# Gated causal-window pooling mixer with output projection, residual and layer norm

A Trainium2 kernel in Tile, and a series of changes to it. Each change is traced through the code, then its result is given.

The kernel first folds `wuT` with `wg` in `fold`, storing the combined weights in `wv_d`. For each half of the sequence, `up` then forms the gate and value projections as seven-product Strassen-style multiplications, applies the causal windows and stores the gated result in `g_d`. `down` multiplies that by `wo` in the same seven-product form, adds the scaled residual and normalises each row. Every product is three PE matmuls (`pair` cuts each into two half-row ones) on float32r high and low parts that ACT and DVE split. A planner, `Plan`, holds buffers in fixed rings, issues operations in dependency order and lets a ring slot be reused only after all users of its previous buffer have been issued; the tile framework adds the semaphores.

## The inputs

The reference program's inputs, by name, type and shape:

~~~text
x: float32 [1, 2048, 1024]
ln_g: float32 [1, 1024]
ln_b: float32 [1, 1024]
pool_w_in: float32 [1, 1024, 4096]
pool_w_grp: float32 [1, 4, 512, 512]
pool_scale: float32 [1, 2048]
pool_w_out: float32 [1, 2048, 1024]
nsa_w_in: float32 [0, 1024, 3632]
nsa_cmp_pos_k: float32 [0, 32, 64]
nsa_cmp_w1_k: float32 [0, 2048, 256]
nsa_cmp_w2_k: float32 [0, 256, 64]
nsa_cmp_pos_v: float32 [0, 32, 64]
nsa_cmp_w1_v: float32 [0, 2048, 256]
nsa_cmp_w2_v: float32 [0, 256, 64]
nsa_w_out: float32 [0, 1024, 1024]
~~~

## The kernel

This version passes the check below.

~~~python
from contextlib import ExitStack
import concourse.bass as bass
import concourse.tile as tile
from concourse import mybir
from concourse._compat import with_exitstack
F32 = mybir.dt.float32
F32R = mybir.dt.float32r
AF = mybir.ActivationFunctionType
OP = mybir.AluOpType
P = 128
S = 2048
D = 1024
DP = 2048
NG = 4
GC = DP // NG
WINDOWS = (2, 4, 8, 16)
ALPHA = 2.0 ** 0.25
EPS = 1e-5
HS = S // 2
KD = D // P
KC = GC // P
NT = DP // P
NP = NT // 2
B = 512
Q = B // 2
OFF = 16
WARM = 19
ORDER = (4, 5, 6, 7, 2, 3, 0, 1)
RIGHT = ((0, "v"), (1, "v"), (4, "z"), (4, "v"), (5, "z"), (5, "v"), (6, "z"), (6, "v"))
W2 = 5
RAW = 6
SCRATCH = 1024
A_SLOT = (0, 1, 6, 2, 3, 4, 5)
class Cell:
    def __init__(self, buf=None):
        self.buf, self.w, self.r = buf, [], []
class Buf:
    def __init__(self, ring, index):
        self.ring, self.index, self.cells, self.users, self.tile = ring, index, {}, [], None
    def __getitem__(self, key):
        if key not in self.cells:
            self.cells[key] = Cell(self)
        return self.cells[key]
class Ring:
    def __init__(self, plan, n, make):
        self.plan, self.n, self.make, self.bufs, self.made = plan, n, make, [], 0
    def take(self, make=None):
        b = Buf(self, len(self.bufs))
        b.make = make or self.make
        b.gate = Op(None, 0, None)
        b.gate.before = [o.gate for o in self.bufs[-1:]]
        if b.index >= self.n:
            b.gate.before += self.bufs[b.index - self.n].users
        b.gate.n = len(self.plan.ops)
        self.plan.ops.append(b.gate)
        self.bufs.append(b)
        return b
class Op:
    def __init__(self, eng, cost, run, size=0):
        self.eng, self.cost, self.run, self.size = eng, cost, run, size
        self.deps, self.succ, self.bufs, self.start, self.before = set(), [], [], None, []
DVE_FIX, DVE_COL = 0.155, 1.04e-3
ACT_FIX, ACT_COL = 0.21, 0.84e-3
MM3 = 0.68
ISSUE = 0.42
RATE = 0.33
LANDING = 2.0
AHEAD = 3.0
SEEN = {"PE": 0.35, "ACT": 0.15, "DVE": 0.15, "POOL": 0.25}
WAIT = 0.15
class Plan:
    def __init__(self):
        self.ops = []
    def add(self, eng, cost, run, R=(), W=(), size=0):
        op = Op(eng, cost, run, size)
        deps = set()
        for c in R:
            deps.update(c.w)
        for c in W:
            deps.update(c.w)
            deps.update(c.r)
        for c in (*R, *W):
            b = c.buf
            if b is not None and b not in op.bufs:
                op.bufs.append(b)
                op.before.append(b.gate)
                if b.index >= b.ring.n:
                    deps.update(b.ring.bufs[b.index - b.ring.n].users)
        for c in R:
            c.r.append(op)
        for c in W:
            c.w, c.r = [op], []
        for b in op.bufs:
            b.users.append(op)
        deps.discard(op)
        op.deps = {d for d in deps if not (d.eng == "PE" and eng == "PE")}
        op.n = len(self.ops)
        self.ops.append(op)
        return op
    def record(self):
        t = 12.0
        for o in self.ops:
            for d in o.deps:
                d.succ.append(o)
            o.then = []
            if o.eng == "PE":
                o.due = t
                t += o.cost
        for o in self.ops:
            for d in o.before:
                d.then.append(o)
            o.then += o.succ
        for o in reversed(self.ops):
            late = min((s.due for s in o.then), default=t + 10 + 1e-3 * o.n)
            if o.eng is None:
                o.due = late
                continue
            gone = LANDING + o.size / RATE / 1e3 if o.size else SEEN[o.eng if isinstance(o.eng, str) else "DVE"]
            late -= o.cost + gone
            o.due = min(o.due, late) if o.eng == "PE" else late
        self.ops = [o for o in self.ops if o.eng is not None]
        engines = ("PE", "ACT", "DVE", "POOL", "SP")
        free = {e: 0.0 for e in engines}
        ready = {e: [] for e in engines}
        pe = [o for o in self.ops if o.eng == "PE"]
        at, bus, done = 0, 0.0, 0
        left = {o: len(o.deps) for o in self.ops}
        est = {o: 0.0 for o in self.ops}
        gone = set()
        for o in self.ops:
            if not o.deps and o.eng != "PE":
                for e in ((o.eng,) if isinstance(o.eng, str) else o.eng):
                    ready[e].append(o)
        def takes(o):
            for b in o.bufs:
                if b.tile is None:
                    for i in range(b.ring.made, b.index + 1):
                        if i >= b.ring.n and any(u.start is None for u in b.ring.bufs[i - b.ring.n].users):
                            return False
            return True
        while done < len(self.ops):
            best = None
            for e in engines:
                if e == "PE":
                    can = [pe[at]] if at < len(pe) and left[pe[at]] == 0 else []
                else:
                    can = ready[e]
                can = [o for o in can if takes(o)]
                if not can:
                    continue
                first = min(max(free[e], est[o], bus - AHEAD if o.size else 0.0) for o in can)
                o = min((o for o in can if est[o] <= first + WAIT), key=lambda o: (o.due, o.n))
                start = max(free[e], est[o])
                if o.size:
                    start = max(start, bus - AHEAD)
                if best is None or start < best[0]:
                    best = (start, e, o)
            assert best is not None, "nothing can run"
            start, e, o = best
            if e == "PE":
                at += 1
            else:
                for r in ((o.eng,) if isinstance(o.eng, str) else o.eng):
                    ready[r].remove(o)
            for b in o.bufs:
                while b.tile is None:
                    r = b.ring
                    r.bufs[r.made].tile = r.bufs[r.made].make()
                    r.made += 1
            if isinstance(o.eng, str):
                o.run()
            else:
                o.run(e)
            free[e] = end = start + o.cost
            o.start = start
            if o.size:
                bus = max(bus, end) + o.size / RATE / 1e3
                end = bus + LANDING
            else:
                end += SEEN[e]
            done += 1
            for s in o.succ:
                est[s] = max(est[s], end)
                left[s] -= 1
                if left[s] == 0 and s.eng != "PE":
                    for r in ((s.eng,) if isinstance(s.eng, str) else s.eng):
                        ready[r].append(s)
        return max(free.values())
@with_exitstack
def pool_mixer_kernel(ctx: ExitStack, tc, x, xT, wuT, wz, wg, scale, wo, ln_g, ln_b, out):
    nc = tc.nc
    plan = Plan()
    const = ctx.enter_context(tc.tile_pool(name="const", bufs=1))
    xp = ctx.enter_context(tc.tile_pool(name="xp", bufs=KD // 2))
    wp = ctx.enter_context(tc.tile_pool(name="wp", bufs=W2))
    rp = ctx.enter_context(tc.tile_pool(name="rp", bufs=RAW))
    zp = ctx.enter_context(tc.tile_pool(name="zp", bufs=2))
    vp = ctx.enter_context(tc.tile_pool(name="vp", bufs=1))
    np_ = ctx.enter_context(tc.tile_pool(name="np", bufs=2))
    sm = ctx.enter_context(tc.tile_pool(name="sm", bufs=4))
    ps = ctx.enter_context(tc.tile_pool(name="ps", bufs=8, space=bass.MemoryType.PSUM))
    dr = ctx.enter_context(tc.tile_pool(name="dr", bufs=1, space=bass.MemoryType.DRAM))
    halo = const.tile([P, NT, OFF], F32, name="halo")
    sc = const.tile([P, NT], F32, name="sc")
    inv = const.tile([P, OFF], F32, name="inv")
    mhalf = const.tile([P, 1], F32, name="mhalf")
    gain = const.tile([P, D], F32, name="gain")
    shift = const.tile([P, D], F32, name="shift")
    wv_d = [dr.tile([P, 2, KD, P], F32, name=f"wv{p}") for p in range(NP)]
    g_d = [[dr.tile([P, 7, B], F32, name=f"g{h}_{p}") for p in range(NP)] for h in range(2)]
    wt_d = [dr.tile([P, 4, B], F32, name=f"wt{k}") for k in range(NP)]
    banks = Ring(plan, 8, lambda: ps.tile([P, B], F32, name="acc"))
    raws = Ring(plan, RAW, lambda: rp.tile([P, 2, B], F32, name="raw"))
    w2s = Ring(plan, W2, lambda: wp.tile([P, 2, 2, B], F32R, name="w2"))
    zr = Ring(plan, 2, lambda: zp.tile([P, 2, HS], F32, name="z"))
    vr = Ring(plan, 1, lambda: vp.tile([P, 2, OFF + HS], F32, name="v"))
    nr = Ring(plan, 2, lambda: np_.tile([P, OFF + HS], F32, name="n"))
    xhs = Ring(plan, KD // 2, lambda: xp.tile([P, 7, B], F32R, name="xh"))
    xls = Ring(plan, KD // 2, lambda: xp.tile([P, 7, B], F32R, name="xl"))
    mvs = Ring(plan, 4, lambda: sm.tile([P, 2], F32, name="mv"))
    rstds = Ring(plan, 4, lambda: sm.tile([P, 1], F32, name="rstd"))
    statss = Ring(plan, 8, lambda: sm.tile([P, 2, 6], F32, name="stats", bufs=8))
    cells = {}
    def cell(*key):
        return cells.setdefault(key, Cell())
    def f32(ap):
        return ap.bitcast(F32)
    def dve(cols, run, R, W):
        return plan.add("DVE", DVE_FIX + DVE_COL * cols, run, R, W)
    def act(cols, run, R, W):
        return plan.add("ACT", ACT_FIX + ACT_COL * cols, run, R, W)
    def dma(kb, run, R, W):
        return plan.add("SP", ISSUE, run, R, W, size=kb)
    def split(cols, hi, lo, src, R, H, L):
        act(cols, lambda: nc.scalar.activation(hi(), src(), AF.Copy), R, H)
        dve(cols, lambda: nc.vector.tensor_sub(lo(), src(), f32(hi())), [*R, *H], L)
    def mm3(o, a, b, first, last, R, W):
        def run():
            (ah, al), (bh, bl), acc = a(), b(), o()
            nc.tensor.matmul(acc, ah, bh, start=first, stop=False, skip_group_check=True)
            nc.tensor.matmul(acc, ah, bl, start=False, stop=False, skip_group_check=True)
            nc.tensor.matmul(acc, al, bh, start=False, stop=last, skip_group_check=True)
        plan.add("PE", MM3, run, R, W)
    SYNC = mybir.DependencyInfo(mybir.DependencyClass.Sync, mybir.DependencyReason.DATA)
    passed = {}
    def pair(banks2, lefts, right, swap, first, last, hand, R):
        def run():
            bh, bl = right()
            both = [(bank.tile, left()) for bank, left in zip(banks2, lefts)]
            gates = [passed.pop(bank, None) for bank in banks2]
            end = []
            for i, (x, y) in enumerate(((0, 0), (0, 1), (1, 0))):
                for half in range(2):
                    n = half ^ swap
                    acc, w = both[n]
                    rows = slice(half * P // 2, (half + 1) * P // 2)
                    ins = nc.tensor.matmul(acc, w[x][rows], (bh, bl)[y][rows], start=first and i == 0,
                                           stop=last and i == 2, skip_group_check=True,
                                           tile_position=(half * P // 2, 0)).ins
                    if i == 0 and gates[n]:
                        tc.add_manual_dep(ins, gates[n], SYNC, reason="bank")
                    if i == 2:
                        end.append(ins.name)
            if hand:
                gate = nc.gpsimd.nop().ins
                for name in end:
                    tc.add_manual_dep(gate, name, SYNC, reason="bank")
                for bank in banks2:
                    passed[bank] = gate.name
        plan.add("PE", MM3, run, R, [bank["d"] for bank in banks2])
    def sums(t, a11, a21, a12, a22, cols, C, T):
        dve(cols, lambda: nc.vector.scalar_tensor_tensor(t()[:, 0], a21(), -1.0, a22(), op0=OP.mult, op1=OP.subtract),
            [C[1], C[3]], [T[0]])
        dve(cols, lambda: nc.vector.scalar_tensor_tensor(t()[:, 1], t()[:, 0], -1.0, a11(),
                                                         op0=OP.mult, op1=OP.subtract), [T[0], C[0]], [T[1]])
        dve(cols, lambda: nc.vector.tensor_sub(t()[:, 2], a11(), a21()), [C[0], C[1]], [T[2]])
        dve(cols, lambda: nc.vector.tensor_sub(t()[:, 3], a12(), t()[:, 1]), [C[2], T[1]], [T[3]])
    accs, wgs = {}, {}
    def fold(g, c):
        if c == 0:
            accs[g] = [banks.take() for _ in range(KD)]
        acc = accs[g]
        if c % 2 == 0:
            rg, tg = raws.take(), w2s.take()
            wgs[g] = tg
            r0 = c * P
            fine = g == 0 and c == 0
            for i in range(2):
                dma(256, lambda i=i: nc.sync.dma_start(rg.tile[:, i], wg[g, r0 + i * P:r0 + (i + 1) * P, :]),
                    [], [rg[i]])
                if fine:
                    split(B, lambda i=i: tg.tile[:, 0, i], lambda i=i: tg.tile[:, 1, i], lambda i=i: rg.tile[:, i],
                          [rg[i]], [tg["h", i]], [tg["l", i]])
                if i == 0 and fine:
                    ru, tu = load_u(g, c)
            if not fine:
                split(2 * B, lambda: tg.tile[:, 0], lambda: tg.tile[:, 1], lambda: rg.tile, [rg[0], rg[1]],
                      [tg["h", 0], tg["h", 1]], [tg["l", 0], tg["l", 1]])
                ru, tu = load_u(g, c)
        else:
            ru, tu = load_u(g, c)
        tg, i = wgs[g], c % 2
        visits = [(b, m, t) for t in range(2) for b in range(2) for m in range(2)]
        if g == 0 and c == 0:
            visits.sort(key=lambda v: v[0])
        for b, m, t in visits:
            lefts = [lambda b=b, cols=slice(n * P, (n + 1) * P): (tu.tile[:, 0, b, cols], tu.tile[:, 1, b, cols])
                     for n in (m, m + 2)]
            pair([acc[4 * b + m], acc[4 * b + m + 2]], lefts, lambda: (tg.tile[:, 0, i], tg.tile[:, 1, i]), t ^ i,
                 c == 0 and t == 0, c == KC - 1 and t == 1, t == 0, [tu["h", b], tu["l", b], tg["h", i], tg["l", i]])
        if c < KC - 1:
            return
        for half in range(2):
            if g == NG - 1 and half == 1:
                e = vr.take(lambda: vp.tile([P, 2, 2, 4, P], F32, name="v"))
            else:
                e = zr.take(lambda: zp.tile([P, 2, 2, 4, P], F32, name="z"))
            for k in range(4):
                def ev(eng, k=k, e=e, half=half):
                    o = e.tile[:, :, :, k, :]
                    a = acc[half * 4 + k].tile.rearrange("p (q c i) -> p q c i", q=2, c=2)
                    if eng == "ACT":
                        nc.scalar.activation(o, a, AF.Copy)
                    else:
                        nc.vector.tensor_copy(o, a)
                plan.add(("ACT", "DVE"), 0.65, ev, [acc[half * 4 + k]["d"]], [e[k]])
            for q in range(2):
                p = 2 * g + q
                dma(512, lambda q=q, p=p, e=e, half=half: nc.sync.dma_start(wv_d[p][:, :, half * 4:half * 4 + 4, :],
                                                                            e.tile[:, q]),
                    [e[k] for k in range(4)], [cell("wv", p, half)])
    def load_u(g, c):
        ru, tu = raws.take(), w2s.take()
        r = g * GC + c * P
        fine = g == 0 and c == 0
        for b in range(2):
            dma(256, lambda b=b: nc.sync.dma_start(ru.tile[:, b], wuT[r:r + P, b * B:(b + 1) * B]), [], [ru[b]])
            if fine:
                split(B, lambda b=b: tu.tile[:, 0, b], lambda b=b: tu.tile[:, 1, b], lambda b=b: ru.tile[:, b],
                      [ru[b]], [tu["h", b]], [tu["l", b]])
        if not fine:
            split(2 * B, lambda: tu.tile[:, 0], lambda: tu.tile[:, 1], lambda: ru.tile, [ru[0], ru[1]],
                  [tu["h", 0], tu["h", 1]], [tu["l", 0], tu["l", 1]])
        return ru, tu
    xh, xl = {}, {}
    GROUP = (0, 1, 1, 3, 3, 3, 3)
    def x_job(h, k, half):
        ra, rs = nr.take(), nr.take()
        if half == 0:
            xh[h, k], xl[h, k] = xhs.take(), xls.take()
        H, L = xh[h, k], xl[h, k]
        cols = slice(half * Q, (half + 1) * Q)
        def blocks(b):
            return b.tile[:, :4 * Q].rearrange("p (a b) -> p a b", a=4)
        for a in range(2):
            kk = k + a * KD // 2
            src = xT[kk * P:(kk + 1) * P, h * HS:(h + 1) * HS].rearrange("p (a b) -> p a b", a=2)[:, :, cols]
            dma(256, lambda a=a, src=src: nc.sync.dma_start(blocks(ra)[:, 2 * a:2 * a + 2], src), [], [ra[a]])
        C = [ra[0], ra[0], ra[1], ra[1]]
        sums(lambda: blocks(rs), *[lambda i=i: blocks(ra)[:, i] for i in range(4)], Q, C, [rs[i] for i in range(4)])
        for to, frm, n, R in ((0, 0, 1, [ra[0]]), (1, 2, 2, [ra[1]]), (3, 0, 4, [rs[i] for i in range(4)])):
            src = rs if to == 3 else ra
            split(n * Q, lambda to=to, n=n: H.tile[:, to:to + n, cols], lambda to=to, n=n: L.tile[:, to:to + n, cols],
                  lambda src=src, frm=frm, n=n: blocks(src)[:, frm:frm + n], R, [H[to, half]], [L[to, half]])
    zs = {}
    def up(h, p, kind):
        e, o, t1, t2 = (raws.take() for _ in range(4))
        for c, b in enumerate((e, o)):
            if kind == "z":
                dma(512, lambda c=c, b=b: nc.sync.dma_start(b.tile.rearrange("p a b -> p (a b)"), wz[p, c]), [], [b["d"]])
            else:
                dma(512, lambda c=c, b=b: nc.sync.dma_start(b.tile.rearrange("p a b -> p (a b)"),
                                                            wv_d[p][:, c].rearrange("p k i -> p (k i)")),
                    [cell("wv", p, 0), cell("wv", p, 1)], [b["d"]])
        w = [w2s.take() for _ in range(4)]
        def sp(i, src, R, n=2):
            split(n * B, lambda: w[i].tile[:, 0, :n], lambda: w[i].tile[:, 1, :n], src, R, [w[i]["h"]], [w[i]["l"]])
        sp(0, lambda: e.tile, [e["d"]])
        dve(B, lambda: nc.vector.tensor_sub(t1.tile[:, 0], e.tile[:, 0], o.tile[:, 0]), [e["d"], o["d"]], [t1[0]])
        dve(B, lambda: nc.vector.tensor_add(t1.tile[:, 1], o.tile[:, 1], t1.tile[:, 0]), [o["d"], t1[0]], [t1[1]])
        sp(1, lambda: t1.tile, [t1[0], t1[1]])
        dve(B, lambda: nc.vector.tensor_sub(t2.tile[:, 0], o.tile[:, 1], o.tile[:, 0]), [o["d"]], [t2[0]])
        dve(B, lambda: nc.vector.tensor_sub(t2.tile[:, 1], e.tile[:, 1], t1.tile[:, 1]), [e["d"], t1[1]], [t2[1]])
        sp(2, lambda: t2.tile, [t2[0], t2[1]])
        sp(3, lambda: o.tile[:, 1:2], [o["d"]], 1)
        acc = {b: banks.take() for b in "YVX"}
        if kind == "z":
            zs[p] = me = zr.take()
            off = 0
        else:
            me = vr.take()
            off = OFF
            if h == 0:
                plan.add("POOL", 0.2, lambda: nc.gpsimd.memset(me.tile[:, :, :OFF], 0.0), [], [me["o"]])
            else:
                plan.add("POOL", 0.3, lambda: nc.gpsimd.tensor_copy(me.tile[:, :, :OFF], halo[:, 2 * p:2 * p + 2, :]),
                         [cell("halo", p)], [me["o"]])
        fin = AF.Silu if kind == "z" else AF.Copy
        def dest(c, half):
            return me.tile[:, c, off + half * B:off + (half + 1) * B]
        def product(j, b, i, n, start):
            slot = A_SLOT[j - 1]
            for k in range(4):
                cols = slice(k * P, (k + 1) * P)
                H, L = xh[h, k], xl[h, k]
                mm3(lambda: acc[b].tile, lambda cols=cols: (w[i].tile[:, 0, n, cols], w[i].tile[:, 1, n, cols]),
                    lambda H=H, L=L: (H.tile[:, slot], L.tile[:, slot]), start and k == 0, k == 3,
                    [w[i]["h"], w[i]["l"], *[X[GROUP[slot], q] for X in (H, L) for q in range(2)]], [acc[b]["d"]])
        def copy(c, half, b, func=AF.Copy):
            act(B, lambda: nc.scalar.activation(dest(c, half), acc[b].tile, func), [acc[b]["d"]], [me[c, half]])
        def add(c, half, b):
            dve(B, lambda: nc.vector.tensor_add(dest(c, half), dest(c, half), acc[b].tile),
                [acc[b]["d"], me[c, half]], [me[c, half]])
        product(1, "Y", 0, 0, True)
        act(B, lambda: nc.scalar.activation(acc["X"].tile, acc["Y"].tile, AF.Copy), [acc["Y"]["d"]], [acc["X"]["d"]])
        product(5, "V", 1, 0, True)
        copy(1, 1, "V")
        product(6, "X", 1, 1, False)
        copy(1, 0, "X")
        product(2, "Y", 0, 1, False)
        copy(0, 0, "Y", fin)
        product(7, "X", 2, 0, False)
        add(1, 1, "X")
        product(3, "V", 3, 0, False)
        add(1, 0, "V")
        product(4, "X", 2, 1, False)
        copy(0, 1, "X", fin)
        if kind == "z":
            act(2 * B, lambda: nc.scalar.activation(me.tile[:, 1], me.tile[:, 1], fin), [me[1, 0], me[1, 1]],
                [me[1, 0], me[1, 1]])
            return
        win = WINDOWS[p // 2]
        z = zs[p]
        if h == 0:
            plan.add("POOL", 0.3, lambda: nc.gpsimd.tensor_copy(halo[:, 2 * p:2 * p + 2, :], me.tile[:, :, HS:]),
                     [me[0, 1], me[1, 1]], [cell("halo", p)])
        for c in range(2):
            V = [me["o"], me[c, 0], me[c, 1]]
            t = 2 * p + c
            cur = None
            if win == 2:
                cur = n = nr.take()
                dve(HS, lambda n=n, c=c: nc.vector.tensor_sub(n.tile[:, OFF:], me.tile[:, c, OFF - 1:OFF + HS - 1],
                                                              me.tile[:, c, OFF:]), V, [n["d"]])
                if h == 0:
                    dve(1, lambda n=n: nc.vector.memset(n.tile[:, OFF:OFF + 1], 0.0), [n["d"]], [n["d"]])
            else:
                d = 1
                while d < win:
                    n = nr.take()
                    def shifted(n=n, s=cur, d=d, c=c):
                        a = me.tile[:, c] if s is None else s.tile
                        lo = OFF - (win - 2 * d)
                        nc.vector.tensor_add(n.tile[:, lo:], a[:, lo:], a[:, lo - d:OFF + HS - d])
                    dve(HS, shifted, V if cur is None else [cur["d"]], [n["d"]])
                    cur = n
                    d *= 2
                if h == 0:
                    dve(OFF, lambda n=n: nc.vector.scalar_tensor_tensor(
                        n.tile[:, OFF:OFF + win - 1], n.tile[:, OFF:OFF + win - 1], float(win), inv[:, :win - 1],
                        op0=OP.mult, op1=OP.mult), [n["d"], cell("inv")], [n["d"]])
                dve(HS, lambda n=n, c=c: nc.vector.scalar_tensor_tensor(
                    n.tile[:, OFF:], n.tile[:, OFF:], 1.0 / win, me.tile[:, c, OFF:], op0=OP.mult, op1=OP.subtract),
                    [n["d"], *V], [n["d"]])
            dve(HS * 1.04, lambda n=n, c=c, t=t: nc.vector.scalar_tensor_tensor(
                z.tile[:, c], n.tile[:, OFF:], sc[:, t:t + 1], z.tile[:, c], op0=OP.mult, op1=OP.mult),
                [n["d"], cell("sc"), z[c, 0], z[c, 1]], [z[c, 0], z[c, 1]])
        def t():
            return me.tile.rearrange("p a b -> p (a b)")[:, :4 * B].rearrange("p (a b) -> p a b", a=4)
        T = [me["t", i] for i in range(4)]
        for c in T:
            c.r = [u for k in ("o", (0, 0), (0, 1), (1, 0), (1, 1)) for u in (*me[k].r, *me[k].w)]
        sums(t, lambda: z.tile[:, 0, :B], lambda: z.tile[:, 0, B:], lambda: z.tile[:, 1, :B], lambda: z.tile[:, 1, B:],
             B, [z[0, 0], z[0, 1], z[1, 0], z[1, 1]], T)
        dma(256, lambda: nc.sync.dma_start(g_d[h][p][:, 0], z.tile[:, 0, :B]), [z[0, 0]], [cell("g", h, p, 0)])
        dma(512, lambda: nc.sync.dma_start(g_d[h][p][:, 1:3], z.tile[:, 1].rearrange("p (a b) -> p a b", a=2)),
            [z[1, 0], z[1, 1]], [cell("g", h, p, 1), cell("g", h, p, 2)])
        for i in (0, 2):
            dma(512, lambda i=i: nc.sync.dma_start(g_d[h][p][:, 3 + i:5 + i], t()[:, i:i + 2]), [T[i], T[i + 1]],
                [cell("g", h, p, 3 + i), cell("g", h, p, 4 + i)])
    def right_sums(k):
        u, v = raws.take(), raws.take()
        for a, b in enumerate((u, v)):
            r = (2 * k + a) * P
            dma(512, lambda r=r, b=b: nc.sync.dma_start(b.tile, wo[r:r + P, :].rearrange("p (a b) -> p a b", a=2)),
                [], [b[0], b[1]])
        b11, b12, b21, b22 = (lambda: u.tile[:, 0]), (lambda: u.tile[:, 1]), (lambda: v.tile[:, 0]), (lambda: v.tile[:, 1])
        dve(B, lambda: nc.vector.tensor_sub(b11(), b11(), b12()), [u[0], u[1]], [u[0]])
        dve(B, lambda: nc.vector.tensor_sub(b12(), b22(), b12()), [u[1], v[1]], [u[1]])
        dve(B, lambda: nc.vector.tensor_add(b22(), b22(), b11()), [v[1], u[0]], [v[1]])
        dve(B, lambda: nc.vector.tensor_sub(b21(), b21(), b22()), [v[0], v[1]], [v[0]])
        dma(512, lambda: nc.sync.dma_start(wt_d[k][:, 0:2], u.tile), [u[0], u[1]], [cell("wt", k, 0), cell("wt", k, 1)])
        dma(512, lambda: nc.sync.dma_start(wt_d[k][:, 2:4], v.tile), [v[0], v[1]], [cell("wt", k, 2), cell("wt", k, 3)])
    def down(h):
        Z = [banks.take() for _ in range(4)]
        Y = [banks.take() for _ in range(4)]
        places = [zr.take(), zr.take(), vr.take()]
        stats = {(half, m): statss.take() for half in range(2) for m in range(4)}
        def row(half, m):
            if half == 0:
                b = places[m // 2]
                return b, lambda: b.tile[:, m % 2]
            if m < 2:
                b = places[2]
                return b, lambda: b.tile[:, m, :D]
            b = places[1 + m]
            return b, lambda: b.tile[:, :D]
        def load_rows(rows):
            for half, m in rows:
                if half == 1 and m >= 2:
                    places.append(nr.take())
                b, r = row(half, m)
                r0 = h * HS + half * B + m * P
                dma(512, lambda r=r, r0=r0: nc.sync.dma_start(r(), x[r0:r0 + P, :]), [], [b[half, m, 0], b[half, m, 1]])
        def load(j, k, raw):
            even, odd = (wo[(2 * k + a) * P:(2 * k + a + 1) * P, :] for a in range(2))
            one, two = slice(0, B), slice(B, D)
            t = wt_d[k]
            right, R = {1: (even[:, one], []), 2: (odd[:, one], []), 3: (odd[:, two], []),
                        4: (t[:, 2], [cell("wt", k, 2)]), 5: (t[:, 0], [cell("wt", k, 0)]),
                        6: (t[:, 3], [cell("wt", k, 3)]), 7: (t[:, 1], [cell("wt", k, 1)])}[j]
            slot = A_SLOT[j - 1]
            dma(256, lambda: nc.sync.dma_start(raw.tile[:, 0], g_d[h][k][:, slot]), [cell("g", h, k, slot)], [raw[0]])
            dma(256, lambda: nc.sync.dma_start(raw.tile[:, 1], right), R, [raw[1]])
        def step_of(j, k):
            raw, w = raws.take(), w2s.take()
            load(j, k, raw)
            split(2 * B, lambda: w.tile[:, 0], lambda: w.tile[:, 1], lambda: raw.tile, [raw[0], raw[1]], [w["h"]], [w["l"]])
            return (lambda: (w.tile[:, 0, 0], w.tile[:, 1, 0])), (lambda: (w.tile[:, 0, 1], w.tile[:, 1, 1])), [w["h"], w["l"]]
        def spare_step(j, k, b):
            raw = raws.take()
            load(j, k, raw)
            split(2 * B, lambda: b.tile[:, 0:2], lambda: b.tile[:, 2:4], lambda: raw.tile, [raw[0], raw[1]],
                  [b["h"]], [b["l"]])
            return (lambda: (b.tile[:, 0], b.tile[:, 2])), (lambda: (b.tile[:, 1], b.tile[:, 3])), [b["h"], b["l"]]
        def rest_step(j, k, bs):
            raw = raws.take()
            load(j, k, raw)
            for i, b in enumerate(bs):
                split(B, lambda b=b: b.tile[:, 4], lambda b=b: b.tile[:, 5], lambda i=i: raw.tile[:, i], [raw[i]],
                      [b["h2"]], [b["l2"]])
            return ((lambda: (bs[0].tile[:, 4], bs[0].tile[:, 5])), (lambda: (bs[1].tile[:, 4], bs[1].tile[:, 5])),
                    [b[c] for b in bs for c in ("h2", "l2")])
        def mm(bank, ops, m, first, last):
            left, right, R = ops
            cols = slice(m * P, (m + 1) * P)
            mm3(lambda: bank[m].tile, lambda: tuple(a[:, cols] for a in left()), right, first, last, R, [bank[m]["d"]])
        def two_steps(bank, steps, swap, first, last):
            for t in range(2):
                for m in range(2):
                    for s, (left, right, R) in enumerate(steps):
                        lefts = [lambda left=left, cols=slice(n * P, (n + 1) * P): tuple(a[:, cols] for a in left())
                                 for n in (m, m + 2)]
                        pair([bank[m], bank[m + 2]], lefts, right, t ^ swap, first and t == 0 and s == 0,
                             last and t == 1 and s == 1, t == 0 and s == 1, R)
        def read(j, m):
            half, n = {1: (0, 0), 2: (0, 0), 6: (0, 1), 5: (1, 1), 7: (1, 1), 3: (0, 1), 4: (1, 0)}[j]
            bank = (Z if j in (2, 5, 3) else Y)[m]
            b, r = row(half, m)
            c = b[half, m, n]
            cols = slice(n * B, (n + 1) * B)
            if j in (1, 6, 5, 4):
                dve(B, lambda: nc.vector.scalar_tensor_tensor(r()[:, cols], r()[:, cols], ALPHA, bank.tile,
                                                              op0=OP.mult, op1=OP.add), [bank["d"], c], [c])
            else:
                dve(B, lambda: nc.vector.tensor_add(r()[:, cols], r()[:, cols], bank.tile), [bank["d"], c], [c])
            if j in (2, 7, 3, 4):
                st = stats[half, m]
                dve(B, lambda: nc.vector.bn_stats(st.tile[:, n, :], r()[:, cols]), [c], [st[n]])
        def norm(half, m):
            b, r = row(half, m)
            st, mv, rstd = stats[half, m], mvs.take(), rstds.take()
            c = [b[half, m, 0], b[half, m, 1]]
            dve(64, lambda: nc.vector.bn_aggr(mv.tile, st.tile.rearrange("p a b -> p (a b)")), [st[0], st[1]], [mv["d"]])
            dve(1, lambda: nc.vector.tensor_scalar_add(rstd.tile, mv.tile[:, 1:2], EPS), [mv["d"]], [rstd["d"]])
            plan.add("POOL", 1.4, lambda: nc.gpsimd.tensor_tensor(rstd.tile, rstd.tile, mhalf, op=OP.pow),
                     [rstd["d"], cell("mhalf")], [rstd["d"]])
            dve(1.04 * D, lambda: nc.vector.scalar_tensor_tensor(r(), r(), mv.tile[:, 0:1], gain, op0=OP.subtract,
                                                                 op1=OP.mult), [mv["d"], cell("gain"), st[0], st[1], *c], c)
            dve(1.04 * D, lambda: nc.vector.scalar_tensor_tensor(r(), r(), rstd.tile, shift, op0=OP.mult, op1=OP.add),
                [rstd["d"], cell("shift"), *c], c)
            r0 = h * HS + half * B + m * P
            dma(512, lambda: nc.sync.dma_start(out[r0:r0 + P, :], r()), c, [])
        def add_x(m):
            b, r = row(1, m)
            dve(B, lambda: nc.vector.scalar_tensor_tensor(Y[m].tile, r()[:, :B], ALPHA, Y[m].tile, op0=OP.mult,
                                                          op1=OP.add), [Y[m]["d"], b[1, m, 0]], [Y[m]["d"]])
        def last_norm(m, pieces):
            b, r = row(1, m)
            st, mv, rstd = stats[1, m], mvs.take(), rstds.take()
            dve(B, lambda: nc.vector.bn_stats(st.tile[:, 0, :], Y[m].tile), [Y[m]["d"]], [st[0]])
            dve(64, lambda: nc.vector.bn_aggr(mv.tile, st.tile.rearrange("p a b -> p (a b)")), [st[0], st[1]], [mv["d"]])
            dve(1, lambda: nc.vector.tensor_scalar_add(rstd.tile, mv.tile[:, 1:2], EPS), [mv["d"]], [rstd["d"]])
            plan.add("POOL", 1.4, lambda: nc.gpsimd.tensor_tensor(rstd.tile, rstd.tile, mhalf, op=OP.pow),
                     [rstd["d"], cell("mhalf")], [rstd["d"]])
            for n in range(2):
                cols = slice(n * B, (n + 1) * B)
                dve(B, lambda n=n, cols=cols: nc.vector.scalar_tensor_tensor(
                    r()[:, cols], Y[m].tile if n == 0 else r()[:, cols], mv.tile[:, 0:1], gain[:, cols],
                    op0=OP.subtract, op1=OP.mult),
                    [mv["d"], cell("gain"), st[0], st[1], Y[m]["d"], b[1, m, n]], [b[1, m, n]])
            r0 = h * HS + B + m * P
            for lo, hi in pieces:
                cols = slice(lo, hi)
                c = b[1, m, "out", lo]
                c.w = [*b[1, m, 0].w, *b[1, m, 1].w]
                dve(hi - lo, lambda cols=cols: nc.vector.scalar_tensor_tensor(
                    r()[:, cols], r()[:, cols], rstd.tile, shift[:, cols], op0=OP.mult, op1=OP.add),
                    [rstd["d"], cell("shift"), c], [c])
                dma((hi - lo) // 2, lambda cols=cols: nc.sync.dma_start(out[r0:r0 + P, cols], r()[:, cols]), [c], [])
        load_rows([(0, m) for m in range(4)] + [(1, 0), (1, 1)])
        n = 0
        for j in (1, 2, 6, 5, 7) if h == 1 else (1, 2, 6, 5, 7, 3, 4):
            bank = Z if j in (2, 5, 3) else Y
            if j == 5:
                load_rows([(1, 2), (1, 3)])
            for i in range(0, NP, 2):
                two_steps(bank, [step_of(j, k) for k in ORDER[i:i + 2]], i // 2 % 2, i == 0 and j in (1, 2, 5), i == NP - 2)
                n += 2
                for q in range((n - 2) // 3, n // 3 if h == 0 else 0):
                    if q < 8:
                        x_job(1, q // 2, q % 2)
            for m in range(4):
                read(j, m)
                if j == 3:
                    norm(0, m)
                if j == 4:
                    norm(1, m)
        if h == 0:
            return
        spare = [(xhs if i % 2 == 0 else xls).take() for i in range(8)]
        ops = {}
        for i, k in enumerate(ORDER):
            ops[3, k] = spare_step(3, k, spare[i])
        for i, k in enumerate(ORDER):
            ops[4, k] = rest_step(4, k, spare[2 * i:2 * i + 2]) if i < 4 else step_of(4, k)
        for m in range(4):
            add_x(m)
        for m in range(4):
            for j, bank in ((3, Z), (4, Y)):
                for i, k in enumerate(ORDER):
                    mm(bank, ops[j, k], m, False, i == NP - 1)
                if j == 3:
                    read(j, m)
                    norm(0, m)
                else:
                    last_norm(m, ((0, D),) if m < 3 else ((0, 384), (384, 768), (768, D)))
    def constants():
        nc.vector.memset(mhalf, -0.5)
    plan.add("POOL", 0.3, lambda: nc.gpsimd.iota(inv, pattern=[[1, OFF]], base=1, channel_multiplier=0,
                                                 allow_small_or_imprecise_dtypes=True), [], [cell("inv")])
    dve(OFF, lambda: nc.vector.reciprocal(inv, inv), [cell("inv")], [cell("inv")])
    dve(1, constants, [], [cell("mhalf")])
    for g in range(NG):
        for c in range(KC):
            fold(g, c)
            i = g * KC + c
            if i % 2 == 0:
                x_job(0, i // 4, i // 2 % 2)
    dma(8, lambda: nc.sync.dma_start(sc, scale), [], [cell("sc")])
    dve(4, lambda: nc.vector.tensor_scalar_mul(sc[:, :GC // P], sc[:, :GC // P], 0.5), [cell("sc")], [cell("sc")])
    dma(512, lambda: nc.sync.dma_start(gain, ln_g.to_broadcast([P, D])), [], [cell("gain")])
    dma(512, lambda: nc.sync.dma_start(shift, ln_b.to_broadcast([P, D])), [], [cell("shift")])
    for h in range(2):
        for i, p in enumerate(ORDER):
            for kind in "zv":
                up(h, p, kind)
                if h == 0 and (i, kind) in RIGHT:
                    right_sums(ORDER[RIGHT.index((i, kind))])
        down(h)
    warm = const.tile([P, 2 * P], mybir.dt.bfloat16, name="warm")
    tiny = const.tile([P, 1], F32, name="tiny")
    nc.vector.memset(warm, 0.0)
    nc.vector.memset(tiny, 0.0)
    nc.scalar.activation(tiny, tiny, AF.Silu)
    acc = ps.tile([P, B], F32, name="acc")
    for i in range(WARM):
        nc.tensor.matmul(acc[:, :2 * P], warm[:, :P], warm, start=True, stop=True)
    plan.record()
_OUT = (1, S, D)
def kernel(**inputs):
    import numpy as np
    import concourse.bacc as bacc
    from concourse.bass_utils import run_bass_kernel_spmd
    x = np.asarray(inputs["x"])[0]
    w_in = np.asarray(inputs["pool_w_in"])[0]
    wz = w_in[:, DP:].reshape(KD, P, NP, 2, P).transpose(2, 3, 1, 0, 4).reshape(NP, 2, P, KD * P)
    host = {
        "x": x,
        "xT": x.T,
        "wuT": w_in[:, :DP].T,
        "wz": wz,
        "wg": np.asarray(inputs["pool_w_grp"])[0],
        "scale": np.asarray(inputs["pool_scale"])[0].reshape(NT, P).T,
        "wo": np.asarray(inputs["pool_w_out"])[0],
        "ln_g": np.asarray(inputs["ln_g"])[0:1],
        "ln_b": np.asarray(inputs["ln_b"])[0:1],
    }
    nc = bacc.Bacc("TRN2", target_bir_lowering=False, num_devices=1, dynamic_dma_scratch_size=SCRATCH)
    arrays, args = {}, {}
    for name, a in host.items():
        a = np.ascontiguousarray(a)
        arrays[f"in_{name}"] = a
        args[name] = nc.dram_tensor(f"in_{name}", a.shape, mybir.dt.from_np(a.dtype), kind="ExternalInput").ap()
    out = nc.dram_tensor("out_y", _OUT, F32, kind="ExternalOutput").ap()
    with tile.TileContext(nc) as tc:
        pool_mixer_kernel(tc, **args, out=out.rearrange("b s d -> (b s) d"))
    r = run_bass_kernel_spmd(nc, [arrays], core_ids=[0])
    return r.results[0]["out_y"]
~~~

## The check

Each version is built for the chip and then run in the instruction-level simulator with its race detector on. The run must end, and the outputs must be finite and agree with the reference within bounds. A version can fail by a data race (a PSUM bank conflict among them), a semaphore race, a deadlock, NaN or inf, wrong values, a read of memory that it has not written, or a refusal by the build. The simulator fills memory that was never written with NaN and refuses most reads of bytes that still belong to an earlier tile. Tile gives a tile its slot at its first write; tiles of one tag take their slots in the order in which the code first writes them, while other ready work may be reordered; a deadlock over slots is found when the kernel is built.

## Change 1, to the kernel above

~~~diff
--- before.py
+++ after.py
@@ -241,33 +241,18 @@
             nc.tensor.matmul(acc, ah, bl, start=False, stop=False, skip_group_check=True)
             nc.tensor.matmul(acc, al, bh, start=False, stop=last, skip_group_check=True)
         plan.add("PE", MM3, run, R, W)
-    SYNC = mybir.DependencyInfo(mybir.DependencyClass.Sync, mybir.DependencyReason.DATA)
-    passed = {}
-    def pair(banks2, lefts, right, swap, first, last, hand, R):
+    def mm3_pair(oa, ob, aa, ab, b, swap, first, last, R, W):
         def run():
-            bh, bl = right()
-            both = [(bank.tile, left()) for bank, left in zip(banks2, lefts)]
-            gates = [passed.pop(bank, None) for bank in banks2]
-            end = []
+            (bh, bl) = b()
+            both = [(oa(), aa()), (ob(), ab())]
             for i, (x, y) in enumerate(((0, 0), (0, 1), (1, 0))):
                 for half in range(2):
-                    n = half ^ swap
-                    acc, w = both[n]
+                    o, w = both[half ^ swap]
                     rows = slice(half * P // 2, (half + 1) * P // 2)
-                    ins = nc.tensor.matmul(acc, w[x][rows], (bh, bl)[y][rows], start=first and i == 0,
-                                           stop=last and i == 2, skip_group_check=True,
-                                           tile_position=(half * P // 2, 0)).ins
-                    if i == 0 and gates[n]:
-                        tc.add_manual_dep(ins, gates[n], SYNC, reason="bank")
-                    if i == 2:
-                        end.append(ins.name)
-            if hand:
-                gate = nc.gpsimd.nop().ins
-                for name in end:
-                    tc.add_manual_dep(gate, name, SYNC, reason="bank")
-                for bank in banks2:
-                    passed[bank] = gate.name
-        plan.add("PE", MM3, run, R, [bank["d"] for bank in banks2])
+                    nc.tensor.matmul(o, w[x][rows], (bh, bl)[y][rows], start=first and i == 0, stop=last and i == 2,
+                                     skip_group_check=True, tile_position=(half * P // 2, 0))
+        plan.add("PE", MM3, run, R, W)
+    PAIRS = ((0, 2, 0), (1, 3, 0), (0, 2, 1), (1, 3, 1))
     def sums(t, a11, a21, a12, a22, cols, C, T):
         dve(cols, lambda: nc.vector.scalar_tensor_tensor(t()[:, 0], a21(), -1.0, a22(), op0=OP.mult, op1=OP.subtract),
             [C[1], C[3]], [T[0]])
@@ -300,14 +285,13 @@
         else:
             ru, tu = load_u(g, c)
         tg, i = wgs[g], c % 2
-        visits = [(b, m, t) for t in range(2) for b in range(2) for m in range(2)]
-        if g == 0 and c == 0:
-            visits.sort(key=lambda v: v[0])
-        for b, m, t in visits:
-            lefts = [lambda b=b, cols=slice(n * P, (n + 1) * P): (tu.tile[:, 0, b, cols], tu.tile[:, 1, b, cols])
-                     for n in (m, m + 2)]
-            pair([acc[4 * b + m], acc[4 * b + m + 2]], lefts, lambda: (tg.tile[:, 0, i], tg.tile[:, 1, i]), t ^ i,
-                 c == 0 and t == 0, c == KC - 1 and t == 1, t == 0, [tu["h", b], tu["l", b], tg["h", i], tg["l", i]])
+        for b in range(2):
+            for m, n, swap in PAIRS:
+                left = [lambda b=b, cols=slice(a * P, (a + 1) * P): (tu.tile[:, 0, b, cols], tu.tile[:, 1, b, cols])
+                        for a in (m, n)]
+                mm3_pair(lambda b=b, m=m: acc[4 * b + m].tile, lambda b=b, n=n: acc[4 * b + n].tile, *left,
+                         lambda: (tg.tile[:, 0, i], tg.tile[:, 1, i]), swap, c == 0 and not swap, c == KC - 1 and swap == 1,
+                         [tu["h", b], tu["l", b], tg["h", i], tg["l", i]], [acc[4 * b + m]["d"], acc[4 * b + n]["d"]])
         if c < KC - 1:
             return
         for half in range(2):
@@ -545,14 +529,12 @@
             left, right, R = ops
             cols = slice(m * P, (m + 1) * P)
             mm3(lambda: bank[m].tile, lambda: tuple(a[:, cols] for a in left()), right, first, last, R, [bank[m]["d"]])
-        def two_steps(bank, steps, swap, first, last):
-            for t in range(2):
-                for m in range(2):
-                    for s, (left, right, R) in enumerate(steps):
-                        lefts = [lambda left=left, cols=slice(n * P, (n + 1) * P): tuple(a[:, cols] for a in left())
-                                 for n in (m, m + 2)]
-                        pair([bank[m], bank[m + 2]], lefts, right, t ^ swap, first and t == 0 and s == 0,
-                             last and t == 1 and s == 1, t == 0 and s == 1, R)
+        def mm_rows(bank, ops, first, last):
+            left, right, R = ops
+            for m, n, swap in PAIRS:
+                a, b = (lambda cols=slice(i * P, (i + 1) * P): tuple(t[:, cols] for t in left()) for i in (m, n))
+                mm3_pair(lambda m=m: bank[m].tile, lambda n=n: bank[n].tile, a, b, right, swap, first and not swap,
+                         last and swap == 1, R, [bank[m]["d"], bank[n]["d"]])
         def read(j, m):
             half, n = {1: (0, 0), 2: (0, 0), 6: (0, 1), 5: (1, 1), 7: (1, 1), 3: (0, 1), 4: (1, 0)}[j]
             bank = (Z if j in (2, 5, 3) else Y)[m]
@@ -614,12 +596,12 @@
             bank = Z if j in (2, 5, 3) else Y
             if j == 5:
                 load_rows([(1, 2), (1, 3)])
-            for i in range(0, NP, 2):
-                two_steps(bank, [step_of(j, k) for k in ORDER[i:i + 2]], i // 2 % 2, i == 0 and j in (1, 2, 5), i == NP - 2)
-                n += 2
-                for q in range((n - 2) // 3, n // 3 if h == 0 else 0):
-                    if q < 8:
-                        x_job(1, q // 2, q % 2)
+            for i, k in enumerate(ORDER):
+                ops = step_of(j, k)
+                mm_rows(bank, ops, i == 0 and j in (1, 2, 5), i == NP - 1)
+                n += 1
+                if h == 0 and n % 3 == 0 and n // 3 <= 8:
+                    x_job(1, (n // 3 - 1) // 2, (n // 3 - 1) % 2)
             for m in range(4):
                 read(j, m)
                 if j == 3:
~~~

The change replaces `pair`, its `gpsimd` nop gates and `two_steps` with `mm3_pair` and `mm_rows`, which issue the half-row matmuls in the `PAIRS` order with no added dependencies. Two things are to be checked: whether matmuls from the two row tiles never write one PSUM bank at the same time, and whether `start` is set only on the first matmul of each bank's accumulation.

`PAIRS` visits banks 0 and 2 with `swap` 0, banks 1 and 3 with `swap` 0, then banks 0 and 2 with `swap` 1. In `fold` at `g == 0`, `c == 0`, `b == 0`, `both[half ^ swap]` sends half 1, rows 64 to 127, into `acc[2]` on the first visit, ending at `i == 2` with the low part. Six matmuls into banks 1 and 3 follow. The third visit opens with half 0, rows 0 to 63, and `both[0 ^ 1]` is `acc[2]` again.

Two row tiles thus write one bank on all 128 partitions. `Plan.add` drops PE-to-PE edges, and the deleted `nc.gpsimd.nop()` gate carried the only semaphore between them. The Trainium skill's page "PSUM — Partial Sum Buffer" says row tiles may not access one bank at the same time and leaves the synchronisation to software. The writes race.

`start` is right: `swap` 0 and `i == 0` start each bank once. `mm_rows` has the same unordered swap, but `fold` runs on PE first.

Verdict: it fails with a data race.

Result: the version failed with a data race.

~~~text
PsumBankConflict: PSUM bank conflict (core 0): PE WRITE(acc_177) and the earlier PE WRITE(acc_177) both use PSUM bank 6, partitions 0-31, and nothing orders them: the earlier instruction is PE instruction #44 and engine PE is only synchronized with PE instructions through #0. PSUM collision: two Tensor Engine matmuls from different row tiles (stationary operands at SBUF partitions 64 and 0, tiling mode 64x128) write the same PSUM bank quadrant (partitions 0-127 and 0-127) without ordering. The PE array runs different row tiles of one tiling mode concurrently; on trn2 this is NRT error 1004 (PSUM_COLLISION) at 4 or more fp32 columns per matmul and silently wrong sums at 1-2 columns. Order the two with a semaphore wait, or put them on different banks. (neuron-cc's scheduler fences such pairs, in a pass concourse does not run; Tile serializes the accesses to each PSUM bank.)
[cut]
~~~

## Change 2, to the kernel above

~~~diff
--- before.py
+++ after.py
@@ -300,14 +300,13 @@
         else:
             ru, tu = load_u(g, c)
         tg, i = wgs[g], c % 2
-        visits = [(b, m, t) for t in range(2) for b in range(2) for m in range(2)]
-        if g == 0 and c == 0:
-            visits.sort(key=lambda v: v[0])
-        for b, m, t in visits:
-            lefts = [lambda b=b, cols=slice(n * P, (n + 1) * P): (tu.tile[:, 0, b, cols], tu.tile[:, 1, b, cols])
-                     for n in (m, m + 2)]
-            pair([acc[4 * b + m], acc[4 * b + m + 2]], lefts, lambda: (tg.tile[:, 0, i], tg.tile[:, 1, i]), t ^ i,
-                 c == 0 and t == 0, c == KC - 1 and t == 1, t == 0, [tu["h", b], tu["l", b], tg["h", i], tg["l", i]])
+        for m in range(KD):
+            b = m // 4
+            cols = slice((m % 4) * P, (m % 4 + 1) * P)
+            mm3(lambda m=m: acc[m].tile,
+                lambda b=b, cols=cols: (tu.tile[:, 0, b, cols], tu.tile[:, 1, b, cols]),
+                lambda: (tg.tile[:, 0, i], tg.tile[:, 1, i]), c == 0, c == KC - 1,
+                [tu["h", b], tu["l", b], tg["h", i], tg["l", i]], [acc[m]["d"]])
         if c < KC - 1:
             return
         for half in range(2):
~~~

The change makes `fold` issue full-row `mm3` products, one bank of `acc` at a time, while `down` keeps the half-row `pair` through `two_steps`. Two things are to be checked: whether the `passed` gates that `two_steps` still uses order its row tiles without `fold`'s calls, and whether each bank of `acc` is started once at `c == 0` and receives every product of its group.

In `two_steps`, `t` is the outer loop, and banks `m` and `m + 2` keep their row tiles through `s` 0 and 1. At `t == 0`, `s == 1`, `hand` makes a nop that depends on both `i == 2` matmuls and enters it in `passed` for both banks. At `t == 1`, `s == 0`, `passed.pop` returns it and each bank's `i == 0` matmul waits. The Trainium skill's page "TensorE: Matmul & The Clock Gate" has matmuls complete in program order, so the gate covers the earlier ones. Across calls `swap` runs 0, 1, 0, 1, so the `t ^ swap` that ends one call begins the next. The keys are `down`'s own banks; nothing from `fold` is needed.

In `fold`, `m` runs 0 to 7 with `b = m // 4` and columns `(m % 4) * P`, one bank per 128 columns of `wuT`. `mm3` starts only its first matmul, at `c == 0`; the other 11 of 3 x 4 accumulate over all 128 rows. Each [128, 512] F32 tile fills its own 2 KiB bank, so no start clears a neighbour.

Verdict: it passes the check.

Result: the version passed the check.

## Change 3, on top of change 2

~~~diff
--- before.py
+++ after.py
@@ -241,33 +241,18 @@
             nc.tensor.matmul(acc, ah, bl, start=False, stop=False, skip_group_check=True)
             nc.tensor.matmul(acc, al, bh, start=False, stop=last, skip_group_check=True)
         plan.add("PE", MM3, run, R, W)
-    SYNC = mybir.DependencyInfo(mybir.DependencyClass.Sync, mybir.DependencyReason.DATA)
-    passed = {}
-    def pair(banks2, lefts, right, swap, first, last, hand, R):
+    def mm3_pair(oa, ob, aa, ab, b, swap, first, last, R, W):
         def run():
-            bh, bl = right()
-            both = [(bank.tile, left()) for bank, left in zip(banks2, lefts)]
-            gates = [passed.pop(bank, None) for bank in banks2]
-            end = []
+            (bh, bl) = b()
+            both = [(oa(), aa()), (ob(), ab())]
             for i, (x, y) in enumerate(((0, 0), (0, 1), (1, 0))):
                 for half in range(2):
-                    n = half ^ swap
-                    acc, w = both[n]
+                    o, w = both[half ^ swap]
                     rows = slice(half * P // 2, (half + 1) * P // 2)
-                    ins = nc.tensor.matmul(acc, w[x][rows], (bh, bl)[y][rows], start=first and i == 0,
-                                           stop=last and i == 2, skip_group_check=True,
-                                           tile_position=(half * P // 2, 0)).ins
-                    if i == 0 and gates[n]:
-                        tc.add_manual_dep(ins, gates[n], SYNC, reason="bank")
-                    if i == 2:
-                        end.append(ins.name)
-            if hand:
-                gate = nc.gpsimd.nop().ins
-                for name in end:
-                    tc.add_manual_dep(gate, name, SYNC, reason="bank")
-                for bank in banks2:
-                    passed[bank] = gate.name
-        plan.add("PE", MM3, run, R, [bank["d"] for bank in banks2])
+                    nc.tensor.matmul(o, w[x][rows], (bh, bl)[y][rows], start=first and i == 0, stop=last and i == 2,
+                                     skip_group_check=True, tile_position=(half * P // 2, 0))
+        plan.add("PE", MM3, run, R, W)
+    PAIRS = ((0, 2, 0), (1, 3, 0), (0, 2, 1), (1, 3, 1))
     def sums(t, a11, a21, a12, a22, cols, C, T):
         dve(cols, lambda: nc.vector.scalar_tensor_tensor(t()[:, 0], a21(), -1.0, a22(), op0=OP.mult, op1=OP.subtract),
             [C[1], C[3]], [T[0]])
@@ -544,14 +529,6 @@
             left, right, R = ops
             cols = slice(m * P, (m + 1) * P)
             mm3(lambda: bank[m].tile, lambda: tuple(a[:, cols] for a in left()), right, first, last, R, [bank[m]["d"]])
-        def two_steps(bank, steps, swap, first, last):
-            for t in range(2):
-                for m in range(2):
-                    for s, (left, right, R) in enumerate(steps):
-                        lefts = [lambda left=left, cols=slice(n * P, (n + 1) * P): tuple(a[:, cols] for a in left())
-                                 for n in (m, m + 2)]
-                        pair([bank[m], bank[m + 2]], lefts, right, t ^ swap, first and t == 0 and s == 0,
-                             last and t == 1 and s == 1, t == 0 and s == 1, R)
         def read(j, m):
             half, n = {1: (0, 0), 2: (0, 0), 6: (0, 1), 5: (1, 1), 7: (1, 1), 3: (0, 1), 4: (1, 0)}[j]
             bank = (Z if j in (2, 5, 3) else Y)[m]
@@ -613,12 +590,13 @@
             bank = Z if j in (2, 5, 3) else Y
             if j == 5:
                 load_rows([(1, 2), (1, 3)])
-            for i in range(0, NP, 2):
-                two_steps(bank, [step_of(j, k) for k in ORDER[i:i + 2]], i // 2 % 2, i == 0 and j in (1, 2, 5), i == NP - 2)
-                n += 2
-                for q in range((n - 2) // 3, n // 3 if h == 0 else 0):
-                    if q < 8:
-                        x_job(1, q // 2, q % 2)
+            for i, k in enumerate(ORDER):
+                ops = step_of(j, k)
+                for m in range(4):
+                    mm(bank, ops, m, i == 0 and j in (1, 2, 5), i == NP - 1)
+                n += 1
+                if h == 0 and n % 3 == 0 and n // 3 <= 8:
+                    x_job(1, (n // 3 - 1) // 2, (n // 3 - 1) % 2)
             for m in range(4):
                 read(j, m)
                 if j == 3:
~~~

The change makes `down` issue full-row `mm` products one step at a time, removes `pair` and `two_steps`, and adds an `mm3_pair` that nothing calls. Two things are to be checked: whether `start` in the new loop falls only on the first product into each `Z` or `Y` bank's accumulation, and whether every `x_job` takes its `nr` buffers before `load_rows([(1, 2), (1, 3)])` takes its own.

The new loop passes `i == 0 and j in (1, 2, 5)` as `first`, and `mm3` uses it only on its first matmul. `j == 1` starts `Y`, and `j` 6, 7 and 4 add to it. `j == 2` starts `Z`; `j == 5` starts `Z` again, after `read(2, m)` has used the first sum, because the write to `bank[m]["d"]` depends on that reader. `j == 3` adds to `Z`. Each of the four banks gets 8 steps per `j`, and only the first of `j` 1, 2 and 5 starts it.

`n` still counts steps, 8 per `j`, now one at a time. Jobs come at 3, 6, ..., 24, which makes eight, and 24 is the last step of `j == 6`. `load_rows([(1, 2), (1, 3)])` stands at the head of `j == 5`, so all 16 job takes of `nr` precede its two.

Each `mm3` contracts all 128 rows as one row tile, so no bank changes row tile and the removed gates have nothing to order. `fold` in the version it starts from uses `mm3` already, so `pair` has no caller left.

Verdict: it passes the check.

Result: the version passed the check.

## Change 4, on top of change 3

~~~diff
--- before.py
+++ after.py
@@ -208,6 +208,7 @@
     shift = const.tile([P, D], F32, name="shift")
     wv_d = [dr.tile([P, 2, KD, P], F32, name=f"wv{p}") for p in range(NP)]
     g_d = [[dr.tile([P, 7, B], F32, name=f"g{h}_{p}") for p in range(NP)] for h in range(2)]
+    ts_d = {kind: [dr.tile([P, 4, B], F32, name=f"ts{kind}{p}") for p in range(NP)] for kind in "zv"}
     wt_d = [dr.tile([P, 4, B], F32, name=f"wt{k}") for k in range(NP)]
     banks = Ring(plan, 8, lambda: ps.tile([P, B], F32, name="acc"))
     raws = Ring(plan, RAW, lambda: rp.tile([P, 2, B], F32, name="raw"))
@@ -241,18 +242,6 @@
             nc.tensor.matmul(acc, ah, bl, start=False, stop=False, skip_group_check=True)
             nc.tensor.matmul(acc, al, bh, start=False, stop=last, skip_group_check=True)
         plan.add("PE", MM3, run, R, W)
-    def mm3_pair(oa, ob, aa, ab, b, swap, first, last, R, W):
-        def run():
-            (bh, bl) = b()
-            both = [(oa(), aa()), (ob(), ab())]
-            for i, (x, y) in enumerate(((0, 0), (0, 1), (1, 0))):
-                for half in range(2):
-                    o, w = both[half ^ swap]
-                    rows = slice(half * P // 2, (half + 1) * P // 2)
-                    nc.tensor.matmul(o, w[x][rows], (bh, bl)[y][rows], start=first and i == 0, stop=last and i == 2,
-                                     skip_group_check=True, tile_position=(half * P // 2, 0))
-        plan.add("PE", MM3, run, R, W)
-    PAIRS = ((0, 2, 0), (1, 3, 0), (0, 2, 1), (1, 3, 1))
     def sums(t, a11, a21, a12, a22, cols, C, T):
         dve(cols, lambda: nc.vector.scalar_tensor_tensor(t()[:, 0], a21(), -1.0, a22(), op0=OP.mult, op1=OP.subtract),
             [C[1], C[3]], [T[0]])
@@ -349,22 +338,31 @@
     zs = {}
     def up(h, p, kind):
         e, o, t1, t2 = (raws.take() for _ in range(4))
+        kept = ts_d[kind][p]
         for c, b in enumerate((e, o)):
+            rows = slice(0, 2 * B) if c == 0 or h == 0 else slice(B, 2 * B)
             if kind == "z":
-                dma(512, lambda c=c, b=b: nc.sync.dma_start(b.tile.rearrange("p a b -> p (a b)"), wz[p, c]), [], [b["d"]])
-            else:
-                dma(512, lambda c=c, b=b: nc.sync.dma_start(b.tile.rearrange("p a b -> p (a b)"),
-                                                            wv_d[p][:, c].rearrange("p k i -> p (k i)")),
-                    [cell("wv", p, 0), cell("wv", p, 1)], [b["d"]])
+                src, R = wz[p, c], []
+            else:
+                src, R = wv_d[p][:, c].rearrange("p k i -> p (k i)"), [cell("wv", p, 0), cell("wv", p, 1)]
+            dma((rows.stop - rows.start) // 2, lambda b=b, src=src, rows=rows: nc.sync.dma_start(
+                b.tile.rearrange("p a b -> p (a b)")[:, rows], src[:, rows]), R, [b["d"]])
         w = [w2s.take() for _ in range(4)]
         def sp(i, src, R, n=2):
             split(n * B, lambda: w[i].tile[:, 0, :n], lambda: w[i].tile[:, 1, :n], src, R, [w[i]["h"]], [w[i]["l"]])
         sp(0, lambda: e.tile, [e["d"]])
-        dve(B, lambda: nc.vector.tensor_sub(t1.tile[:, 0], e.tile[:, 0], o.tile[:, 0]), [e["d"], o["d"]], [t1[0]])
-        dve(B, lambda: nc.vector.tensor_add(t1.tile[:, 1], o.tile[:, 1], t1.tile[:, 0]), [o["d"], t1[0]], [t1[1]])
+        if h == 0:
+            dve(B, lambda: nc.vector.tensor_sub(t1.tile[:, 0], e.tile[:, 0], o.tile[:, 0]), [e["d"], o["d"]], [t1[0]])
+            dve(B, lambda: nc.vector.tensor_add(t1.tile[:, 1], o.tile[:, 1], t1.tile[:, 0]), [o["d"], t1[0]], [t1[1]])
+            dve(B, lambda: nc.vector.tensor_sub(t2.tile[:, 0], o.tile[:, 1], o.tile[:, 0]), [o["d"]], [t2[0]])
+            dve(B, lambda: nc.vector.tensor_sub(t2.tile[:, 1], e.tile[:, 1], t1.tile[:, 1]), [e["d"], t1[1]], [t2[1]])
+        for i, t in enumerate((t1, t2)):
+            there, c = kept[:, 2 * i:2 * i + 2], cell("ts", kind, p, i)
+            if h == 0:
+                dma(512, lambda t=t, there=there: nc.sync.dma_start(there, t.tile), [t[0], t[1]], [c])
+            else:
+                dma(512, lambda t=t, there=there: nc.sync.dma_start(t.tile, there), [c], [t[0], t[1]])
         sp(1, lambda: t1.tile, [t1[0], t1[1]])
-        dve(B, lambda: nc.vector.tensor_sub(t2.tile[:, 0], o.tile[:, 1], o.tile[:, 0]), [o["d"]], [t2[0]])
-        dve(B, lambda: nc.vector.tensor_sub(t2.tile[:, 1], e.tile[:, 1], t1.tile[:, 1]), [e["d"], t1[1]], [t2[1]])
         sp(2, lambda: t2.tile, [t2[0], t2[1]])
         sp(3, lambda: o.tile[:, 1:2], [o["d"]], 1)
         acc = {b: banks.take() for b in "YVX"}
~~~

The change stores `t1` and `t2` to `ts_d` in the first half, reloads them in the second instead of recomputing them, and then loads only the upper half of `o`. Two things are to be checked: whether no second-half operation reads `o.tile[:, 0]`, and whether each reload from `ts_d` follows its store and returns the same sums to the same places.

With `h == 1`, `rows` for `o` is `slice(B, 2 * B)`, which is `o.tile[:, 1]`. The four sums into `t1` and `t2`, three of which read `o.tile`, now stand under `if h == 0`. What still reads `o` in the second half is `sp(3, lambda: o.tile[:, 1:2], [o["d"]], 1)`, which reads just the loaded columns, and `sp(0, ...)` reads `e`, still loaded whole. The unwritten half of `o` has no reader.

The first half stores `t1.tile` to `kept[:, 0:2]` and `t2.tile` to `kept[:, 2:4]`; the second half reads the same slices back. `kept` is chosen by `kind` and `p`, and `wz[p]` and `wv_d[p]` do not vary with `h`, so the sums are equal. The store writes `cell("ts", kind, p, i)` and the reload reads it, so the store is issued first. The Trainium skill's page "DMA: Bandwidth & Descriptors" demands a completion wait there, and the tile framework supplies it, since `ts_d` holds pool tiles. `sp(1, ...)` and `sp(2, ...)` wait on `t[0]` and `t[1]`, which the reload writes.

Verdict: it passes the check.

Result: the version passed the check.

## Change 5, on top of change 3

~~~diff
--- before.py
+++ after.py
@@ -208,6 +208,7 @@
     shift = const.tile([P, D], F32, name="shift")
     wv_d = [dr.tile([P, 2, KD, P], F32, name=f"wv{p}") for p in range(NP)]
     g_d = [[dr.tile([P, 7, B], F32, name=f"g{h}_{p}") for p in range(NP)] for h in range(2)]
+    ts_d = {kind: [dr.tile([P, 4, B], F32, name=f"ts{kind}{p}") for p in range(NP)] for kind in "zv"}
     wt_d = [dr.tile([P, 4, B], F32, name=f"wt{k}") for k in range(NP)]
     banks = Ring(plan, 8, lambda: ps.tile([P, B], F32, name="acc"))
     raws = Ring(plan, RAW, lambda: rp.tile([P, 2, B], F32, name="raw"))
@@ -241,18 +242,6 @@
             nc.tensor.matmul(acc, ah, bl, start=False, stop=False, skip_group_check=True)
             nc.tensor.matmul(acc, al, bh, start=False, stop=last, skip_group_check=True)
         plan.add("PE", MM3, run, R, W)
-    def mm3_pair(oa, ob, aa, ab, b, swap, first, last, R, W):
-        def run():
-            (bh, bl) = b()
-            both = [(oa(), aa()), (ob(), ab())]
-            for i, (x, y) in enumerate(((0, 0), (0, 1), (1, 0))):
-                for half in range(2):
-                    o, w = both[half ^ swap]
-                    rows = slice(half * P // 2, (half + 1) * P // 2)
-                    nc.tensor.matmul(o, w[x][rows], (bh, bl)[y][rows], start=first and i == 0, stop=last and i == 2,
-                                     skip_group_check=True, tile_position=(half * P // 2, 0))
-        plan.add("PE", MM3, run, R, W)
-    PAIRS = ((0, 2, 0), (1, 3, 0), (0, 2, 1), (1, 3, 1))
     def sums(t, a11, a21, a12, a22, cols, C, T):
         dve(cols, lambda: nc.vector.scalar_tensor_tensor(t()[:, 0], a21(), -1.0, a22(), op0=OP.mult, op1=OP.subtract),
             [C[1], C[3]], [T[0]])
@@ -349,13 +338,15 @@
     zs = {}
     def up(h, p, kind):
         e, o, t1, t2 = (raws.take() for _ in range(4))
+        kept = ts_d[kind][p]
         for c, b in enumerate((e, o)):
+            rows = slice(0, 2 * B) if c == 0 or h == 0 else slice(B, 2 * B)
             if kind == "z":
-                dma(512, lambda c=c, b=b: nc.sync.dma_start(b.tile.rearrange("p a b -> p (a b)"), wz[p, c]), [], [b["d"]])
-            else:
-                dma(512, lambda c=c, b=b: nc.sync.dma_start(b.tile.rearrange("p a b -> p (a b)"),
-                                                            wv_d[p][:, c].rearrange("p k i -> p (k i)")),
-                    [cell("wv", p, 0), cell("wv", p, 1)], [b["d"]])
+                src, R = wz[p, c], []
+            else:
+                src, R = wv_d[p][:, c].rearrange("p k i -> p (k i)"), [cell("wv", p, 0), cell("wv", p, 1)]
+            dma((rows.stop - rows.start) // 2, lambda b=b, src=src, rows=rows: nc.sync.dma_start(
+                b.tile.rearrange("p a b -> p (a b)")[:, rows], src[:, rows]), R, [b["d"]])
         w = [w2s.take() for _ in range(4)]
         def sp(i, src, R, n=2):
             split(n * B, lambda: w[i].tile[:, 0, :n], lambda: w[i].tile[:, 1, :n], src, R, [w[i]["h"]], [w[i]["l"]])
~~~

The change allocates `ts_d`, removes the uncalled `mm3_pair` and `PAIRS`, and makes `up` load only the upper columns of `o` when `h` is 1. Two things are to be checked: whether the column slice `rows` matches between `b.tile` and `src` for both kinds, and whether every part of `o.tile` that the sums into `t1` and `t2` read has been written in that pass.

`b.tile` is [128, 2, 512], so its rearranged view has 1024 columns. `wz[p, c]` has `KD * P`, also 1024, and `wv_d[p][:, c]` flattens 8 x 128 to the same. `rows` cuts both sides alike: 0 to 1024 for `e`, and 512 to 1024 for `o` when `h` is 1. The slices match for both kinds.

The sums are unchanged and run in both halves. `tensor_sub(t1.tile[:, 0], e.tile[:, 0], o.tile[:, 0])` and `tensor_sub(t2.tile[:, 0], o.tile[:, 1], o.tile[:, 0])` read columns 0 to 511 of `o`. In `up(1, 4, "z")`, the first call of the second half, no instruction writes them. The one load marks `o["d"]` as written, so the plan lets the DVE go on once columns 512 to 1023 have landed.

`raws` has 6 slots, long since in reuse, so columns 0 to 511 of that slot still belong to an earlier `raw` tile, and the simulator refuses the read. Whatever those columns hold is not this call's weight, so `t1` and `t2` would be wrong in any case. `kept` is assigned and never read, so `ts_d` supplies nothing.

Verdict: it reads memory that it has not written, or goes out of bounds.

Result: the version read memory that it had not written, or went out of bounds.

~~~text
RuntimeError: Attempt to read data for sbuf tensor raw_4160 (id: 441) accessed memory that's potentially conflicting with
  - raw_4043 (line 214, id: 425)
~~~
